# A change to a kernel

A Trainium2 kernel in raw Bass. Each change is traced through the code before it is run; then its result is given, and at the end why.

## The inputs

From the reference program:

~~~python
D_MODEL = 1024
BATCH = 1
SEQ = 256
DEPTH = 1
DEC_BATCH = 8
DEC_SEQ = 4
PAST_LEN = 2048
PAGE_SIZE = 128
A_HEADS = 8
A_HEAD_DIM = 64
A_WIDTH = A_HEADS * A_HEAD_DIM
DILATED = ((128, 1), (512, 4), (2048, 16))
WIN_MAX = max(w for w, _ in DILATED)
QB = 128
POOL_WINDOWS = (2, 4, 8, 16)
POOL_GROUPS = len(POOL_WINDOWS)
B_WIDTH = D_MODEL - A_WIDTH
POOL_GROUP_DIM = B_WIDTH // POOL_GROUPS
POOL_STATE = max(POOL_WINDOWS) - 1
MIX_IN = 3 * A_WIDTH + B_WIDTH
MIX_OUT = A_WIDTH + B_WIDTH
N_MEM = 256
X_HEADS = 4
X_HEAD_DIM = D_MODEL // X_HEADS
X_WIDTH = X_HEADS * X_HEAD_DIM
N_EXPERTS = 32
TOP_K = 4
D_FF = D_MODEL
SWIGLU_LIMIT = 7.0
SWIGLU_ALPHA = 1.702
MOE_BLOCK = 128
N_BUCKETS = 32
REL_MAX_DIST = WIN_MAX
RMS_EPS = 1e-6
NEG = -1e30
kernel_name = 'hybrid_dilated_pool_moe_decode_step'
_drawn_inputs = setup_inputs
def setup_inputs(seed: int = 0) -> dict:
    key = jax.random.key(seed)
    ks = iter(jax.random.split(key, 32))
    def nrm(shape, scale=1.0):
        return jax.random.normal(next(ks), shape, jnp.float32) * scale
    def gain(shape):
        return 1.0 + nrm(shape, 0.05)
    lb = min(WIN_MAX, PAST_LEN)
    return {
        'x_prompt': nrm((BATCH, SEQ, D_MODEL)),
        'x_sample': nrm((DEC_BATCH, DEC_SEQ, D_MODEL)),
        'cache_k_win': nrm((DEPTH, DEC_BATCH, lb, A_HEADS, A_HEAD_DIM)),
        'cache_v_win': nrm((DEPTH, DEC_BATCH, lb, A_HEADS, A_HEAD_DIM)),
        'state_pool': nrm((DEPTH, DEC_BATCH, POOL_STATE, B_WIDTH)),
        'cache_mem_k': nrm((DEPTH, DEC_BATCH, N_MEM, X_HEADS, X_HEAD_DIM)),
        'cache_mem_v': nrm((DEPTH, DEC_BATCH, N_MEM, X_HEADS, X_HEAD_DIM)),
        'mem_prompt': nrm((BATCH, N_MEM, D_MODEL)),
        'rel_bias': nrm((N_BUCKETS, A_HEADS), 0.5),
        'g_mix': gain((DEPTH, D_MODEL)),
        'w_in': nrm((DEPTH, D_MODEL, MIX_IN), D_MODEL ** -0.5),
        'w_pool': nrm((DEPTH, POOL_GROUPS, POOL_GROUP_DIM, POOL_GROUP_DIM), POOL_GROUP_DIM ** -0.5),
        'pool_scale': gain((DEPTH, B_WIDTH)),
        'w_out': nrm((DEPTH, MIX_OUT, D_MODEL), MIX_OUT ** -0.5),
        'g_mem': gain((DEPTH, D_MODEL)),
        'g_x': gain((DEPTH, D_MODEL)),
        'w_xq': nrm((DEPTH, D_MODEL, X_WIDTH), D_MODEL ** -0.5),
        'w_xk': nrm((DEPTH, D_MODEL, X_WIDTH), D_MODEL ** -0.5),
        'w_xv': nrm((DEPTH, D_MODEL, X_WIDTH), D_MODEL ** -0.5),
        'w_xo': nrm((DEPTH, X_WIDTH, D_MODEL), X_WIDTH ** -0.5),
        'g_ff': gain((DEPTH, D_MODEL)),
        'w_router': nrm((DEPTH, D_MODEL, N_EXPERTS), D_MODEL ** -0.5),
        'b_router': nrm((DEPTH, N_EXPERTS), 0.01),
        'w_gate_up': nrm((DEPTH, N_EXPERTS, D_MODEL, 2 * D_FF), D_MODEL ** -0.5),
        'b_gate_up': nrm((DEPTH, N_EXPERTS, 2 * D_FF), 0.01),
        'w_down': nrm((DEPTH, N_EXPERTS, D_FF, D_MODEL), D_FF ** -0.5),
        'b_down': nrm((DEPTH, N_EXPERTS, D_MODEL), 0.01),
        'g_final': gain((D_MODEL,)),
    }
def setup_inputs(seed=0):
    import zlib
    import numpy as np
    out = dict(_drawn_inputs(seed))
    spreads = {}
    factors = {'g_x': 3.142, 'b_gate_up': 8.0, 'b_down': 8.0}
    for name, (base, spread) in spreads.items():
        noise = np.random.default_rng([zlib.crc32(name.encode()), seed]).standard_normal(out[name].shape)
        drawn = base * np.exp(spread * noise) if base else spread * noise
        out[name] = __import__('jax').numpy.asarray(drawn.astype(out[name].dtype))
    for name, factor in factors.items():
        out[name] = (out[name] * factor).astype(out[name].dtype)
    return out
~~~

## The kernel

This version passes the check below. Parts that the changes do not touch are left out, as marked.

~~~python
import math
from contextlib import ExitStack
import concourse.bass as bass
import numpy as np
from concourse import mybir
P = 128
D = 1024
KC = D // P
SEQ, DEC_B, DEC_T = 256, 8, 4
NS = DEC_B * DEC_T
T = SEQ + NS
TOK = [(0, P), (P, P), (SEQ, NS)]
# ... lines 13 to 41 left out
def constants():
    dist = 255 - np.arange(TOEP)
    count = (dist <= 128).astype(int) + (dist % 4 == 0) + (dist % 16 == 0)
    ok = (dist >= 0) & (count > 0)
    toep = bias_rows(dist, np.where(ok, np.log(np.maximum(count, 1)), NEG))
# ... lines 47 to 55 left out
    qb, qt = np.arange(NS)[None, :] // DEC_T, np.arange(NS)[None, :] % DEC_T
    fresh_mask = np.where((kb == qb) & (kt <= qt), np.where(kt == qt, math.log(3.0), 0.0), NEG)
# ... lines 58 to 79 left out
def build(nc, i, o):
# ... lines 81 to 84 left out
    with ctx:
        def sb(name, shape, dt=f32):
            return ctx.enter_context(nc.sbuf_tensor(name, shape, dt))
        def sem(name):
            return ctx.enter_context(nc.semaphore(name))
# ... lines 90 to 141 left out
        before = mkTf[:, 256:384]
# ... lines 143 to 176 left out
        logit = att[:, 4096:4192].rearrange("p (t n) -> p t n", n=EXPERTS)
        top = att[:, 4192:4216].rearrange("p (t n) -> p t n", n=8)
        idxf = att[:, 4216:4240].rearrange("p (t n) -> p t n", n=8)
        gate = sb("gate", [P, 3, TOPK])
        hot = att[:, 4240:4624].rearrange("p (t k n) -> p t k n", k=TOPK, n=EXPERTS)
        msk = att[:, 4624:4720].rearrange("p (t n) -> p t n", n=EXPERTS)
        gmat = att[:, 4720:4816].rearrange("p (t n) -> p t n", n=EXPERTS)
        posn = att[:, 4816:4912].rearrange("p (t n) -> p t n", n=EXPERTS)
        prodr = att[:, 4912:5296].rearrange("p (t k n) -> p t k n", k=TOPK, n=EXPERTS)
        gT = att[0:EXPERTS, 5336:5336 + T]
        brow = att[:, 5632:5664]
        cntf = att[0:1, 5664:5665]
        table = att[:, 5760:5760 + 3 * NTAB].rearrange("p (t n) -> p t n", n=NTAB)
        expert1 = att[0:96, 6260:6260 + NTAB]
        parts = att[0:96, 6912:7936].bitcast(bf16)
        braw = att[0:96, 8000:10048]
        bdn = scr[0:EXPERTS, 0:D]
        onehot = att[:, 0:192].bitcast(bf16).rearrange("p (t n) -> p t n", n=2 * CAP)
        xe = [att[:, 8000 + 1024 * s:9024 + 1024 * s].rearrange("p (k n) -> p k n", n=2 * CAP) for s in range(2)]
        gc, uc, gu, sg = (att[:, 512 * s:512 * s + 512] for s in (1, 2, 3, 4))
        aT = att[:, 2560:3072].rearrange("p (j h n) -> p j h n", j=4, h=2)
        act_ = uc
        pick = att[0:96, 3776:3808].bitcast(bf16)
        gated = att[:, 3808:4192].rearrange("p (t n) -> p t n", n=2 * CAP)
        back = [att[:, 4240:4240 + T], att[:, 4912:4912 + T]]
        gfin = mvf[:, 0:D]
        taf, tbf = (a[:, :, :].rearrange("p k n -> p (k n)") for a in (ta, tb))
        xout = [wf[:, 4096 + D * t:4096 + D * t + D] for t in range(3)]
        ye = [tbf[:, 0:D], tbf[:, D:2 * D]]
        hparts = [mkTf[:, 512:2048].bitcast(bf16).rearrange("p (s n) -> p s n", n=D),
                  taf[:, 0:1536].bitcast(bf16).rearrange("p (s n) -> p s n", n=D)]
        hparts2 = mvf[0:96, 1024:1536].bitcast(bf16)
        rest = scr[:, D:2 * D]
        MROWS = [P, P, 3 * NS]
        TURN = 7
        bank = [ctx.enter_context(nc.psum_tensor(f"bank{b}", [P, 512], f32)) for b in range(8)]
        sx_bank = bank[7]
        jobs = []
        def add(*name):
            jobs.append(name)
        for t in range(3):
            for h in range(2):
                add("tr1", t, h)
        add("toep")
        for c in range(4):
            add("u", c)
        for c in range(3):
            add("qkv", 0, c)
        add("state"), add("qkv", 2)
        add("utp"), add("uts"), add("trq", 2), add("trk", 2), add("fresh", 0), add("fresh", 1), add("trq", 0), add("trk", 0)
        for c in range(3):
            add("qkv", 1, c)
# ... lines 229 to 235 stand in the diff
        FILL = {(b, lot): [] for b in range(DEC_B) for lot in range(2)}
        for t in range(2):
            for h in range(2):
                FILL[0, t].append(("trm", t, h))
        for n, (t, h) in enumerate([(0, 0), (0, 1), (1, 0), (1, 1)]):
            FILL[1 + n // 2, n % 2].append(("mk", t, h))
            FILL[3, n // 2].append(("trmk", t, h))
            FILL[3 + n, 1].append(("mv", t, h))
        for lot in range(2):
            for f in FILL[0, lot]:
                add(*f)
# ... lines 247 to 255 stand in the diff
                add(*f)
            add("qb", b, 3), add("o", b - 1), add("s", b, 0), add("s", b, 1)
# ... lines 258 to 265 stand in the diff
        add("pvt", DEC_B - 2), add("o", DEC_B - 1), add("out", 0, 0), add("out", 0, 1), add("pv", DEC_B - 1)
        add("out", 1, 0), add("out", 1, 1), add("pvt", DEC_B - 1), add("out", 2)
        for b in range(2):
            for m in range(2):
                add("trck", b, m, 0), add("trck", b, m, 1)
        for t in range(3):
            add("tr2", t, 0), add("tr2", t, 1)
        for c in range(8):
            add("xq", c)
        XUNITS = [(hp, qt) for hp in range(2) for qt in range(2)]
        CROSS = [("keys", 2), ("scores", 1), ("xs", 0), ("keys", 3), ("scores", 2), ("xs", 1), ("xpt", 0), ("keys", 4), ("scores", 3),
                 ("xo_", 0), ("keys", 5), ("scores", 4), ("xs", 2), ("xpt", 1), ("keys", 6), ("scores", 5), ("xo_", 1), ("keys", 7),
                 ("scores", 6), ("xs", 3), ("scores", 7), ("xpt", 2), ("xo_", 2)]
        for kind, n in CROSS:
            if kind == "keys":
                for m in range(2):
                    add("trck", n, m, 0), add("trck", n, m, 1)
            elif kind != "scores":
                add(kind, n)
        add("xpts"), add("xpt", 3), add("xo_", 3)
        for g in range(2):
            for h in range(2):
                add("pvx", g, h)
        for g in range(2):
# ... lines 290 to 296 stand in the diff
        bank_free = [sem(f"bank_free{b}") for b in range(TURN)]
        def place(name):
            n = number[name]
            return n % TURN, n // TURN
        def take(pe, *name):
            b, use = place(name)
            if use:
                pe.wait_ge(bank_free[b], use)
            return bank[b], bank_full[b]
        def product(eng, *name):
            b, use = place(name)
            eng.wait_ge(bank_full[b], use + 1)
            return bank[b], bank_free[b]
        def read_out(eng, *name):
            b, use = place(name)
            eng.wait_ge(bank_free[b], use + 1)
        loaded = {}
        def load(eng, name, out, in_):
            eng.dma_start(out, in_).then_inc(loaded[name], 16)
        for n in ("x0", "x1", "x2", "rel", "cbias", "cfresh", "cfirst", "ident", "before", "iota", "gcol", "wr",
                  "state", "wpool", "pscale", "toep", "mem", "expert", "diag", "xdiag", "braw0", "braw1", "braw2", "brow", "bdn",
                  "gfin", "anti"):
            loaded[n] = sem(f"loaded_{n}")
        gff_in = sem("gff_in")
        wide_in = [sem(f"wide_in{k}") for k in range(KC)]
        slim_in = [sem(f"slim_in{k}") for k in range(KC)]
        wide_used = sem("wide_used")
        w_read = sem("w_read")
        slim_used = sem("slim_used")
        out_used = sem("out_used")
        k_in = [sem("k_in0"), sem("k_in1")]
        v_in = sem("v_in")
        late_k, late_v = sem("late_k"), sem("late_v")
        ck_in = [sem(f"ck_in{s}") for s in range(4)]
        cv_in = [sem(f"cv_in{s}") for s in range(8)]
        toep_out = sem("toep_out")
        consts = sem("consts")
        cleared = sem("cleared")
        squares = sem("squares")
        normed = sem("normed")
        rb_rep = sem("rb_rep")
        rooted = sem("rooted")
        rdiag_in = sem("rdiag_in")
        front_full = sem("front_full")
        rrow_in = sem("rrow_in")
        pooled = sem("pooled")
        summed = sem("summed")
        expd = sem("expd")
        scaled = sem("scaled")
        scored = sem("scored")
        gmax = sem("gmax")
        shifted = sem("shifted")
        sexp = sem("sexp")
        zpart = sem("zpart")
        zall = sem("zall")
        prob = sem("prob")
        xs_part = sem("xs_part")
        xs_full = sem("xs_full")
        qm_in = sem("qm_in")
        xmax_in = sem("xmax_in")
        xexp = sem("xexp")
        xprob = sem("xprob")
        parts_in = sem("parts_in")
        qrows_in = sem("qrows_in")
        qparts_in = sem("qparts_in")
        toph = sem("toph")
        hots = sem("hots")
        gexp = sem("gexp")
        gmats = sem("gmats")
        most_in = sem("most_in")
        stored = {n: sem(f"stored_{n}") for n in ("copies", "kv", "pool", "mk", "mv", "y")}
        dve_done = sem("dve_done")
        act_done = sem("act_done")
        pool_done = sem("pool_done")
        onehot_in, pick_in, xe_in, xg_full, gc_in, uc_in, gu_in, sg_in, a_in, at_full, at_in, y_read = (
            sem(n) for n in ("onehot_in", "pick_in", "xe_in", "xg_full", "gc_in", "uc_in", "gu_in", "sg_in", "a_in", "at_full",
                             "at_in", "y_read"))
        gated_in, back_full, back_in, z_full, z_read = (sem(n) for n in ("gated_in", "back_full", "back_in", "z_full", "z_read"))
        xsum = sem("xsum")
        tall = sem("tall")
        hparts_in = sem("hparts_in")
        scale_in = sem("scale_in")
        rows_in = sem("rows_in")
        early_sum = sem("early_sum")
# ... lines 381 to 386 stand in the diff
        bank_z, bank_x = bank[5:7], bank[7]
        ROUTED = (0, 2, 1)
        BACK = [(0, 0), (2, None), (0, 1), (1, 0), (1, 1)]
        LAST = (2, 0, 1)
        KEEP = PAST - DEC_T
        pieces = []
        for b in range(DEC_B):
            for src, dst in (("cache_k_win", "k_win_sample"), ("cache_v_win", "v_win_sample")):
                for h in range(2):
                    pieces.append(tuple(ap.rearrange("s h d -> (s h d)").rearrange("(c j a n) -> c a j n", c=2, a=16, j=8)[h]
                                        for ap in (o[dst][0, b, 0:KEEP], i[src][0, b, DEC_T:PAST])))
        w_in = i["w_in"][0].rearrange("(k p) n -> k p n", p=P)
        def wch(name):
            return i[name][0].rearrange("(k p) n -> k p n", p=P)
        SLIM = ["w_xk", "w_xv", "w_out", "w_xq", "w_xo"]
        LEAVES = [0, 4, 1, 5, 2, 6, 3, 7]
        SLIM_LAST = [("mk", 1, 1), ("mv", 1, 1), ("out", 2), ("xq", 7), None]
        ident_rows, second_rows = i["c_ident"], i["x_prompt"][0, P:2 * P, :]
        block = ctx.enter_context(nc.Block())
        @block.sync
        def _(sp):
            for t in (0, 2):
                t0, n = TOK[t]
                src = i["x_prompt"][0, t0:t0 + n, :] if t < 2 else i["x_sample"].rearrange("b t d -> (b t) d")
                load(sp, f"x{t}", x[0:n, t, :], src)
            load(sp, "gcol", gcol[:, :, :], i["g_all"])
            load(sp, "rel", rb[0:BUCKETS, :], i["rel_bias"])
            load(sp, "cbias", cb[:, 0:TOEP + 6 * P + 4 * NS], i["c_bias"])
            for k in range(KC):
                sp.dma_start(wide[:, k, :], w_in[k]).then_inc(wide_in[k], 16)
            load(sp, "cfresh", fmask[:, :], i["c_fresh"])
            load(sp, "state", state, i["state_pool"][0].rearrange("b s d -> (b s) d"))
            load(sp, "cfirst", bs, i["c_first"])
            load(sp, "wpool", wpool, i["w_pool"][0].rearrange("g c e -> c g e"))
            load(sp, "pscale", pscale[:, :], i["pool_scale_col"])
            load(sp, "iota", iota[:, :], i["c_iota"])
            def copy(n):
                for _ in range(n):
                    dst, src = pieces.pop(0)
                    sp.dma_start(dst, src).then_inc(stored["copies"], 16)
            def slim_first(ks):
                for k in ks:
                    sp.dma_start(slim[:, k, :], wch("w_xk")[k]).then_inc(slim_in[k], 16)
            def slim_round(r):
                if r and r != 3:
                    b, use = place(SLIM_LAST[r - 1])
                    sp.wait_ge(bank_full[b], use + 1)
                src = wch(SLIM[r])
                for n, k in enumerate(LEAVES if r == 3 else range(KC)):
                    if r == 3:
                        sp.wait_ge(out_used, n // 2 + 1)
                    sp.dma_start(slim[:, k, :], src[k]).then_inc(slim_in[k], 16)
            def window(dst, cache, b, s):
                src = cache[0, b]
                sp.dma_start(dst[:, 0:4, :], src[PAST - 512:PAST].rearrange("(p t) h d -> p t (h d)", p=P)).then_inc(s, 16)
                far = src.rearrange("(p t) h d -> p t (h d)", p=P)[0:96, 0:4, :].rearrange("(g r) t n -> r g t n", r=3)
                for r in range(3):
                    sp.dma_start(dst[r:P:4, 4:8, :], far[r]).then_inc(s, 16)
            sp.wait_ge(cleared, 1)
            src = i["cache_k_win"][0, 0]
            sp.dma_start(near_first, src[PAST - 512:PAST].rearrange("(p t) h d -> p t (h d)", p=P)).then_inc(k_in[0], 16)
            far = src.rearrange("(p t) h d -> p t (h d)", p=P)[0:96, 0:4, :].rearrange("(g r) t n -> r g t n", r=3)
            for r in range(3):
                sp.dma_start(far_first[r:P:4], far[r]).then_inc(k_in[0], 16)
            b, use = place(("tr1", 2, 1))
            sp.wait_ge(bank_full[b], use + 1)
            sp.wait_ge(squares, 3)
            load(sp, "mem", hn[:, 0:2, :], i["mem_prompt"][0].rearrange("(p t) d -> p t d", p=P))
            load(sp, "diag", own, i["c_diag"])
            load(sp, "anti", anti, i["c_anti"])
            copy(COPIES.pop(0))
            sp.wait_ge(toep_out, 16)
            sp.wait_ge(squares, 5)
            skew = bass.AP(toep_dram.tensor, 0, [[1, P], [TOEP, HEADS], [1, SEQ]])
            load(sp, "toep", bias, skew)
            slim_first(range(6))
            copy(COPIES.pop(0))
            sp.wait_ge(w_read, 3)
            window(kwin[1], i["cache_k_win"], 1, k_in[1])
            sp.wait_ge(w_read, 5)
            window(kwin[0], i["cache_k_win"], 2, k_in[0])
            sp.wait_ge(w_read, 7)
            window(vwin, i["cache_v_win"], 0, v_in)
            sp.wait_ge(scored, 1)
            slim_first(range(6, KC))
            copy(COPIES.pop(0))
            for b in range(1, DEC_B):
# ... lines 474 to 486 stand in the diff
                sp.dma_start(dst, i[name][0, b].rearrange("(p m) h d -> p m (h d)", p=P)).then_inc(s, 16)
            for b in range(4):
                cache_mem(cmem[b], "cache_mem_k", b, ck_in[b])
            copy(COPIES.pop(0))
            slim_round(3)
            bb, use = place(("pvt", DEC_B - 1))
            sp.wait_ge(bank_full[bb], use + 1)
            for b in range(4):
                cache_mem(cmem[4 + b], "cache_mem_v", b, cv_in[b])
            for s in range(3):
                load(sp, f"braw{s}", braw[32 * s:32 * s + 32, :], i["b_gate_up"][0])
            bb, use = place(("tr2", 1, 1))
            sp.wait_ge(bank_full[bb], use + 1)
            load(sp, "xdiag", xown, i["c_xdiag"])
            for b in range(4, DEC_B):
                bb, use = place(("trck", b - 4, 1, 1))
                sp.wait_ge(bank_full[bb], use + 1)
                cache_mem(cmem[b - 4], "cache_mem_k", b, ck_in[b - 4])
                if b == 5:
                    copy(COPIES.pop(0))
            slim_round(4)
            for b in range(4, DEC_B):
                bb, use = place(("trck", b, 1, 1))
                sp.wait_ge(bank_full[bb], use + 1)
                cache_mem(cmem[b - 4], "cache_mem_v", b, cv_in[b])
            copy(COPIES.pop(0))
            b, use = place(("xo_", 3))
            sp.wait_ge(bank_full[b], use + 1)
            load(sp, "before", before, i["c_before"])
            load(sp, "wr", wr, i["w_router"][0].rearrange("(p k) n -> p k n", k=KC))
            copy(COPIES.pop(0))
            b, use = place(("pvxt", 1))
            sp.wait_ge(bank_full[b], use + 1)
            load(sp, "bdn", bdn, i["b_down"][0])
            load(sp, "brow", brow, bass.AP(i["b_router"].tensor, 0, [[0, P], [1, EXPERTS]]))
            load(sp, "expert", expert1, i["c_expert"])
            sp.wait_ge(stored["mv"], 16)
            load(sp, "gfin", gfin, i["g_final_rows"])
            def gate_up(e, c):
                rows = i["w_gate_up"][0, e].rearrange("e d n -> (e d) n") if not isinstance(e, int) else i["w_gate_up"][0, e]
                return rows.rearrange("(p k) n -> p k n", k=KC)[:, 2 * c:2 * c + 2, :]
            def down(e, h):
                rows = i["w_down"][0, e].rearrange("e d n -> (e d) n") if not isinstance(e, int) else i["w_down"][0, e]
                return rows[512 * h:512 * h + 512, :].rearrange("(p j) n -> p j n", j=4)
            def step0():
                sp.wait_ge(wide_used, 8)
                for c in range(4):
                    sp.dma_start(wide[:, 2 * c:2 * c + 2, :], gate_up(0, c)).then_inc(wide_in[2 * c], 16)
                copy(COPIES.pop(0))
                for h in range(2):
                    sp.wait_ge(slim_used, 4 * h + 4)
                    sp.dma_start(slim[:, 4 * h:4 * h + 4, :], down(0, h)).then_inc(slim_in[4 * h], 16)
# ... lines 539 to 546 left out
            copy(len(pieces))
# ... lines 548 to 645 left out
        def _(act):
# ... lines 647 to 717 left out
            def unit_pt(u):
                w = 2 * P * (UNITS[u][1] + 1)
                ps, s = product(act, "pt", u)
# ... lines 721 to 833 left out
            read_out(act, "xo", 0, 0), read_out(act, "xo", 0, 1)
            root(16, P, x[:, 0, :], hn[:, 0, :])
            read_out(act, "xo", 2)
# ... lines 837 to 845 left out
            read_out(act, "xo", 1, 1)
            A(hn[:, 1, 512:D], x[:, 1, 512:D], ACT.Square, accum_out=meansq[:, 17:18]).then_inc(early_sum, 1)
            read_out(act, "xo", 1, 0)
# ... lines 849 to 895 left out
        def _(dve):
# ... lines 897 to 902 left out
            def inverse_root(col, n, count):
                dve.wait_ge(squares, count)
# ... lines 905 to 911 left out
            def norm(col, n, src, dst, count):
                inverse_root(col, n, count)
# ... lines 914 to 980 left out
            def logits(u):
                hp, qt = UNITS[u]
                nk = P * (qt + 1)
                if u >= 2:
                    b_, use = place(("pt", u - 2))
# ... lines 986 to 1022 left out
            def row(b, t):
                kw, pd = kwin[b % 2], prod if b else prod_first
                ps, s = product(dve, "qb", b, t)
                if b:
                    pair = kw[:, 0:8, :].rearrange("p (k s) n -> p k s n", k=2)[:, :, t, :]
                    V.tensor_tensor(pd[:, 0:2, :], pair, ps[:, :].unsqueeze(1).broadcast_to([P, 2, AW]), ALU.mult)
                    if t == 0:
                        dve.wait_ge(late_k, b + 1)
                    V.tensor_tensor(pd[:, 2, :], kw[:, 8, :], ps[:, :], ALU.mult).then_inc(s, 1)
                else:
                    V.tensor_tensor(pd[:, 0, :], near_first[:, t, :], ps[:, :], ALU.mult)
                    V.tensor_tensor(pd[:, 1, :], far_first[:, t, :], ps[:, :], ALU.mult)
                    if t == 0:
                        dve.wait_ge(late_k, 1)
                    V.tensor_tensor(pd[:, 2, :], late_first, ps[:, :], ALU.mult).then_inc(s, 1)
                read_out(dve, "qb", b, t)
                link(V.tensor_reduce(S_[b % 2][:, :, t, :], pd.rearrange("p k (h d) -> p k h d", d=HD), AX.X, ALU.add))
# ... lines 1040 to 1052 left out
            for t in range(DEC_T):
                row(0, t)
# ... lines 1055 to 1060 left out
            row(1, 0), shift(0)
            logits(0)
            for b in range(1, DEC_B):
# ... lines 1064 to 1067 left out
                for t in range(0 if b > 1 else 1, DEC_T):
                    row(b, t)
# ... lines 1070 to 1151 left out
            def largest(t):
                n = TOK[t][1]
                ps, s = product(dve, "route", t)
                V.scalar_tensor_tensor(out=logit[0:n, t, :], in0=ps[0:n, 0:EXPERTS], scalar=stat[0:n, 16 + t:17 + t], in1=brow[0:n, :],
                                       op0=ALU.mult, op1=ALU.add).then_inc(s, 1)
                read_out(dve, "route", t)
# ... lines 1158 to 1163 left out
            def slots(t):
                n = TOK[t][1]
                ps, s = product(dve, "pos", t)
                V.tensor_copy(posn[0:n, t, :], ps[0:n, 0:EXPERTS]).then_inc(s, 1)
                read_out(dve, "pos", t)
# ... lines 1169 to 1173 left out
            def scale_of(t, n, count):
                inverse_root(16 + t, n, count)
                dve.sem_inc(scale_in, 1)
            def gained_half(h):
                for kh in range(2):
                    ps, s = product(dve, "tr3", 1, h, kh)
# ... lines 1180 to 1191 left out
            residual("xo", 0)
            scale_of(0, P, 9)
            residual("xo", 2)
            gained("tr3", tb, gff, (0,))
            scale_of(2, NS, 10)
            residual("xo", 1, (1,))
# ... lines 1198 to 1201 left out
            gained("tr3", tb, gff, (2,))
            largest(2)
            gained_half(1)
            residual("xo", 1, (0,))
# ... lines 1206 to 1224 left out
            ps, s = product(dve, "count")
# ... lines 1226 to 1317 left out
        def _(pe):
            M = nc.tensor.matmul
            TR = nc.tensor.transpose
            def transposes(name, count, tiles=(0, 1, 2)):
                for t in tiles:
                    t0, n = TOK[t]
                    pe.wait_ge(normed, count + t)
# ... lines 1325 to 1412 left out
            def row(b, t):
                ps, s = take(pe, "qb", b, t)
                r = DEC_T * b + t
                M(ps[:, :], rowsel[:, r:r + 1].broadcast_to([96, P]), qparts, start=True, stop=True).then_inc(s, 1)
            ROWS_AT = {0: (0, 1), 2: (2,), 3: (3,)}
            tk = [take(pe, "qkv", 1, c) for c in range(3)]
            for k in range(KC):
# ... lines 1420 to 1425 left out
                for t in ROWS_AT.get(k, ()):
                    pe.wait_ge(qparts_in, 1)
                    row(0, t)
            row(1, 0), row(1, 1)
# ... lines 1430 to 1440 left out
            def turned(u):
                hp, qt = UNITS[u]
                pe.wait_ge(scaled, u + 1)
                ps, s = take(pe, "pt", u)
# ... lines 1445 to 1449 left out
            def unit_values(u):
                hp, qt = UNITS[u]
                read_out(pe, "pt", u)
# ... lines 1453 to 1481 left out
                        if k == KC - 1:
                            ins.then_inc(tk[h][1], 1)
            round_ = [1]
            def fill(name):
                kind, t, h = name
                if kind == "trm":
                    ps, s = take(pe, *name)
                    for c in range(4):
                        ins = TR(ps[:, P * c:P * c + P], hn[:, t, 512 * h + P * c:512 * h + P * c + P], ident[:, :])
                    ins.then_inc(s, 1)
                elif kind in ("mk", "mv"):
                    if h == 0:
                        read_out(pe, "trm", t, 0), read_out(pe, "trm", t, 1)
                    ps, s = take(pe, *name)
                    for k in range(KC):
                        if t == 0 and h == 0:
                            pe.wait_ge(slim_in[k], 16 if kind == "mk" else 32)
                        ins = M(ps[:, :], ta[:, k, P * t:P * t + P], slim[:, k, 512 * h:512 * h + 512], start=k == 0, stop=k == KC - 1)
                    ins.then_inc(s, 1)
                else:
                    read_out(pe, "mk", t, h)
                    ps, s = take(pe, *name)
                    for c in range(4):
                        ins = TR(ps[:, P * c:P * c + P], hn[:, t, 512 * h + P * c:512 * h + P * c + P], ident[:, :])
                    ins.then_inc(s, 1)
            def values(b):
                pe.wait_ge(prob, b + 1)
                pe.wait_ge(v_in, 64 * (b + 1))
                ps, s = take(pe, "pv", b)
                flat = pr[:, :, :, :].rearrange("p k t h -> p k (t h)")
                for k, kind in enumerate((0, 1, 2, 3)):
                    if kind == 2:
                        pe.wait_ge(late_v, b + 1)
                    for t in range(DEC_T):
                        g = slice(32 * t, 32 * t + 32)
                        if kind == 3:
                            ins = M(ps[g, :], flat[0:NS, 3, :], vn[0:NS, 2, :], start=False, stop=True, tile_position=(0, 32 * t))
                        else:
                            ins = M(ps[g, :], flat[:, kind, :], vwin[:, 8 if kind == 2 else 4 * kind + t, :], start=k == 0, stop=False)
                ins.then_inc(s, 1)
            def turn_values(b):
                read_out(pe, "pv", b)
                ps, s = take(pe, "pvt", b)
                for c in range(4):
                    ins = M(ps[:, 4 * c:4 * c + 4], kept[:, P * c:P * c + P], own[:, AW:AW + DEC_T], start=True, stop=True)
                ins.then_inc(s, 1)
            for lot in range(2):
                for f in FILL[0, lot]:
                    fill(f)
            pe.wait_ge(loaded["wpool"], 16)
            for g in range(4):
                pe.wait_ge(pooled, g + 1)
# ... lines 1534 to 1541 stand in the diff
                for f in FILL[b, 0]:
                    fill(f)
                row(b, 3)
                unit_values(b - 1)
                scores(b)
# ... lines 1547 to 1554 stand in the diff
            turn_values(DEC_B - 2)
            unit_values(DEC_B - 1)
            round_[0] = 3
            read_out(pe, "o", DEC_B - 1)
            rows_times("out", 0, tb, P, 0)
            values(DEC_B - 1)
            rows_times("out", 1, tb, P, P)
            turn_values(DEC_B - 1)
            read_out(pe, "pvt", DEC_B - 1)
            rows_times("out", 2, tb, NS, SEQ)
            def turn_keys(b):
                pe.wait_ge(ck_in[b % 4], 16 * (b // 4 + 1))
                for m in range(2):
                    for h in range(2):
                        ps, s = take(pe, "trck", b, m, h)
                        for c in range(4):
                            ins = TR(ps[:, P * c:P * c + P], cmem[b % 4][:, m, 512 * h + P * c:512 * h + P * c + P], ident[:, :])
                        ins.then_inc(s, 1)
            turn_keys(0), turn_keys(1)
            transposes("tr2", 2)
            for t in range(3):
                read_out(pe, "tr2", t, 0), read_out(pe, "tr2", t, 1)
            for c in range(8):
                ps, s = take(pe, "xq", c)
                for k in range(KC):
                    if c == 0:
                        pe.wait_ge(slim_in[k], 64)
                    ins = M(ps[:, 0:T], slim[:, k, P * c:P * c + P], ta[:, k, :], start=k == 0, stop=k == KC - 1)
                ins.then_inc(s, 1)
            def cross_scores(b):
                for m in range(2):
                    read_out(pe, "trck", b, m, 0), read_out(pe, "trck", b, m, 1)
                for c in range(2):
                    for h in range(XH):
                        q0 = QB * (2 * h + c) + NS * b
                        ins = M(sx_bank[32 * h:32 * h + 32, 0:NMEM], qm[:, q0:q0 + 32], ktm[b % 2][:, 2 * h + c, :],
                                start=b == 0 and c == 0, stop=b == DEC_B - 1 and c == 1)
                ins.then_inc(xs_full if b == DEC_B - 1 else xs_part, 1)
            def xscores(u):
                hp, qt = XUNITS[u]
                ps, s = take(pe, "xs", u)
                for h in range(2):
                    for c in range(2):
                        k = 2 * (2 * hp + h) + c
                        ins = M(ps[:, 256 * h:256 * h + 256], tb[:, k, P * qt:P * qt + P], mkT[:, k, :], start=c == 0, stop=c == 1)
                ins.then_inc(s, 1)
            def xturned(u):
                pe.wait_ge(scaled, 9 + u)
                ps, s = take(pe, "xpt", u)
                for h in range(2):
                    for c in range(2):
                        z = P * (2 * h + c)
                        ins = TR(ps[:, z:z + P], lg[u % 2][:, h, P * c:P * c + P], ident[:, :])
# ... lines 1608 to 1636 left out
            ins.then_inc(s, 1)
            xturned(3)
            xvalues(3)
            read_out(pe, "xpts")
            for g in range(2):
                tk = [take(pe, "pvx", g, h) for h in range(2)]
                for h in range(2):
                    for m in range(2):
                        for r in range(4):
                            b = 4 * g + r
                            if h == 0 and m == 0:
                                pe.wait_ge(cv_in[b], 16)
                            v = cmem[4 + b if b < 4 else b - 4]
                            ins = M(tk[h][0][32 * r:32 * r + 32, :], pxT[:, m, b, :], v[:, m, 512 * h:512 * h + 512], start=m == 0, stop=m == 1)
                    ins.then_inc(tk[h][1], 1)
            pe.wait_ge(loaded["xdiag"], 16)
            for g in range(2):
                read_out(pe, "pvx", g, 0), read_out(pe, "pvx", g, 1)
                ps, s = take(pe, "pvxt", g)
                for c in range(KC):
                    ins = M(ps[:, 16 * c:16 * c + 16], xkept[g][:, P * c:P * c + P], xown[:, D:D + 16], start=True, stop=True)
                ins.then_inc(s, 1)
            b_, use = place(("pvxt", 1))
            pe.wait_ge(bank_full[b_], use + 1)
            pe.sem_inc(wide_used, 8)
            read_out(pe, "pvxt", 1)
            round_[0] = 5
            for u in range(4):
                read_out(pe, "xo_", u)
            def turned_rows(t):
                t0, n = TOK[t]
                src = x[0:n, t, :].rearrange("n (p k) -> n k p", k=KC)
                for h in range(2):
                    ps, s = take(pe, "tr3", t, h)
                    for c in range(4):
                        ins = TR(ps[:, P * c:P * c + n], src[:, 4 * h + c, :], ident[0:n, 0:n])
                    ins.then_inc(s, 1)
            def turned_half(h):
                src = x[:, 1, :].rearrange("n (p k) -> n k p", k=KC)
                for kh in range(2):
                    ps, s = take(pe, "tr3", 1, h, kh)
                    for c in range(4):
                        rows = src[:, 4 * kh + c, 64 * h:64 * h + 64]
                        out = ps[64 * h:64 * h + 64, P * c:P * c + P]
                        ins = M(out, rows, ident[:, :], start=True, stop=True) if h else TR(out, rows, ident[:, :])
                    ins.then_inc(s, 1)
            def route(t):
                t0, n = TOK[t]
                read_out(pe, "tr3", t, 0), read_out(pe, "tr3", t, 1)
                ps, s = take(pe, "route", t)
                for k in range(KC):
                    ins = M(ps[0:n, 0:EXPERTS], tb[:, k, t0:t0 + n], wr[:, k, :], start=k == 0, stop=k == KC - 1)
# ... lines 1689 to 1699 stand in the diff
                    ins = M(tk[0][:, :], ta[:, k, P:2 * P], slim[:, k, 512 * h:512 * h + 512], start=k == 0, stop=k == KC - 1)
                    if k == KC - 1:
                        ins.then_inc(tk[1], 1)
                    elif h == 0:
                        ins.then_inc(slim_used, 1)
            def position(t):
                n = TOK[t][1]
                at = ROUTED.index(t)
                pe.wait_ge(hots, at + 1)
                ps, s = take(pe, "pos", t)
                for t_ in ROUTED[:at]:
                    m = TOK[t_][1]
                    M(ps[0:n, 0:EXPERTS], ones[0:m, 0:n], msk[0:m, t_, :], start=t_ == 0, stop=False)
                M(ps[0:n, 0:EXPERTS], before[0:n, 0:n], msk[0:n, t, :], start=at == 0, stop=True).then_inc(s, 1)
            rows_times("xo", 0, ta, P, 0)
            rows_times("xo", 2, ta, NS, SEQ)
            read_out(pe, "xo", 0, 0), read_out(pe, "xo", 0, 1)
            turned_rows(0)
            tile1 = {1: take(pe, "xo", 1, 1)}
            half_times(1, range(KC))
            pe.wait_ge(loaded["wr"], 16)
            route(0)
            read_out(pe, "xo", 2)
            turned_rows(2)
            tile1[0] = take(pe, "xo", 1, 0)
            half_times(0, range(KC // 2))
            route(2)
            read_out(pe, "xo", 1, 1)
            turned_half(1)
            pe.wait_ge(loaded["before"], 16)
            position(0)
            half_times(0, range(KC // 2, KC))
# ... lines 1732 to 1742 stand in the diff
            for t, (t0, n) in enumerate(TOK):
                ins = M(ps[0:1, 0:EXPERTS], ones[0:n, 0:1], msk[0:n, t, :], start=t == 0, stop=t == 2)
            ins.then_inc(s, 1)
            def gather(n, half, bk=bank_x):
                for k in range(4 * half, 4 * half + 4):
                    c = 2 * CAP * (k % 4)
                    for t in range(2):
                        for s in range(3):
                            M(bk[:, c:c + 2 * CAP], hparts[t][:, s, P * k:P * k + P], onehot[:, t, :], start=t == 0 and s == 0, stop=False)
                    ins = M(bk[:, c:c + 2 * CAP], hparts2[:, P * k:P * k + P], onehot[0:96, 2, :], start=False, stop=True)
                ins.then_inc(xg_full, 1)
            pe.wait_ge(hparts_in, 1)
            pe.wait_ge(onehot_in, 2)
            pe.wait_ge(bf_in, 5)
            gather(0, 0)
            for name in jobs[-TURN:]:
                read_out(pe, *name)
            pe.wait_ge(bf_in, 6)
            gather(0, 1, bank_t)
            pe.wait_ge(parts_in, 1)
            half = [slice(0, CAP), slice(CAP, 2 * CAP)]
            def give_back(pair, q, buf, first=False):
                t, h = BACK[q]
                t0, m = TOK[t]
                if q == 0 and first:
                    pe.wait_ge(gt_in, 1)
                    pe.wait_ge(loaded["bdn"], 16)
                elif q == 0:
                    pe.wait_ge(back_in, pair + 1)
                    pe.wait_ge(y_read, 2 * pair + 3)
                if q != 1:
                    pe.wait_ge(z_read, 5 * (pair + 1) + max(q, 1))
                for h in ([h] if t < 2 else range(2)):
                    out = bank_z[q % 2][:, :] if t < 2 else bank_z[q % 2][NS * h:NS * h + NS, :]
                    if first:
                        ins = M(out, gT[:, t0:t0 + m], bdn[:, 512 * h:512 * h + 512], start=True, stop=True)
                    else:
                        ins = M(out, back[buf][:, t0:t0 + m], ye[buf][:, 512 * h:512 * h + 512], start=True, stop=True)
                ins.then_inc(z_full, 1)
            def step_(n, i, pair, first=False):
                buf = 1 - i // 2
                pe.wait_ge(pick_in, n + 1)
                for q, bk in enumerate((bank_g, bank_u)):
                    for h in range(2):
                        c = D * q + 512 * h
                        M(bk[half[h], :], pick, parts[:, c:c + 512], start=True, stop=False)
                pe.wait_ge(xe_in, 1 if first and i == 0 else n + 2)
                rows = xe[i // 2][:, :, CAP * (i % 2):CAP * (i % 2) + CAP]
                for k in range(KC):
                    if k == 4 and first and i == 0:
                        pe.wait_ge(xe_in, 2)
                    if k % 2 == 0:
# ... lines 1795 to 1869 left out
    ins = {n: nc.dram_tensor(f"in_{n}", a.shape, _mybir.dt.from_np(a.dtype), kind="ExternalInput").ap() for n, a in arrays.items()}
# ... lines 1871 to 1874 left out
~~~

## The check

Each version is built for the chip and then run in the instruction-level simulator with its race detector on. The run must end, and the outputs must be finite and agree with the reference within bounds. A version can fail by a data race, a semaphore race, a deadlock, NaN or inf, wrong values, a read of memory that it has not written, or a refusal by the build. The simulator fills memory that was never written with NaN and refuses most reads of bytes that still belong to an earlier tile.

## Change 1, to the kernel above

~~~diff
--- before.py
+++ after.py
@@ -229,7 +229,8 @@
         for t in range(DEC_T):
             add("qb", 0, t)
         add("qb", 1, 0), add("qb", 1, 1), add("trq", 1), add("trk", 1)
-        COPIES = [4, 1, 3, 1, 2, 2, 2, 2, 2, 2, 3, 2, 2, 2]
+        COPIES = [4, 1, 3, 2, 2, 3, 2, 2, 2]
+        STEP_COPIES = {1: (1, 1), 2: (1, 0), 4: (1, 1), 5: (1, 0), 6: (1, 1)}
         ROUND_AT = {3: 1, 7: 2}
         UNITS = [(hp, qt) for hp in range(4) for qt in range(2)]
         add("s", 0, 0), add("s", 0, 1)
@@ -247,9 +248,7 @@
         for g in range(4):
             add("pool", g)
         for b in range(1, DEC_B):
-            if b == 1:
-                add("qb", b, 2)
-            add("pt", b - 1)
+            add("qb", b, 2), add("pt", b - 1)
             if b >= 2:
                 add("pvt", b - 2)
             for f in FILL[b, 0]:
@@ -258,8 +257,6 @@
             if b + 1 < DEC_B:
                 add("qb", b + 1, 0), add("qb", b + 1, 1)
             add("pv", b - 1)
-            if b + 1 < DEC_B:
-                add("qb", b + 1, 2)
             for f in FILL[b, 1]:
                 add(*f)
         add("pt", DEC_B - 1)
@@ -290,7 +287,7 @@
             add("pvxt", g)
         add("xo", 0, 0), add("xo", 0, 1), add("xo", 2), add("tr3", 0, 0), add("tr3", 0, 1), add("xo", 1, 1), add("route", 0)
         add("tr3", 2, 0), add("tr3", 2, 1), add("xo", 1, 0), add("route", 2), add("tr3", 1, 1, 0), add("tr3", 1, 1, 1), add("pos", 0)
-        add("route", 1), add("pos", 2), add("tr3", 1, 0, 0), add("tr3", 1, 0, 1), add("pos", 1), add("count")
+        add("tr3", 1, 0, 0), add("tr3", 1, 0, 1), add("route", 1), add("pos", 2), add("pos", 1), add("count")
         number = {name: n for n, name in enumerate(jobs)}
         assert len(number) == len(jobs)
         bank_full = [sem(f"bank_full{b}") for b in range(TURN)]
@@ -381,6 +378,7 @@
         early_root = sem("early_root")
         bf_in = sem("bf_in")
         left_in = sem("left_in")
+        upper_in = sem("upper_in")
         gt_full, gt_in = sem("gt_full"), sem("gt_in")
         fin = sem("fin")
         bank_g, bank_u, bank_t, bank_b, bank_y = bank[0:5]
@@ -474,13 +472,14 @@
                 if 1 < b < DEC_B - 1:
                     sp.wait_ge(scored, b)
                     window(kwin[(b + 1) % 2], i["cache_k_win"], b + 1, k_in[(b + 1) % 2])
+                ahead, behind = STEP_COPIES.get(b, (0, 0))
+                copy(ahead)
                 if b in ROUND_AT:
                     slim_round(ROUND_AT[b])
                 bb, use = place(("pv", b - 1))
                 sp.wait_ge(bank_full[bb], use + 1)
                 window(vwin, i["cache_v_win"], b, v_in)
-                if b not in ROUND_AT:
-                    copy(COPIES.pop(0))
+                copy(behind)
             copy(COPIES.pop(0))
             sp.wait_ge(scored, DEC_B)
             def cache_mem(dst, name, b, s):
@@ -1534,8 +1533,7 @@
                 ps, s = take(pe, "pool", g)
                 M(ps[:, 0:T], wpool[:, g, :], dT[:, g, :], start=True, stop=True).then_inc(s, 1)
             for b in range(1, DEC_B):
-                if b == 1:
-                    row(b, 2)
+                row(b, 2)
                 turned(b - 1)
                 if b >= 2:
                     turn_values(b - 2)
@@ -1547,8 +1545,6 @@
                 if b + 1 < DEC_B:
                     row(b + 1, 0), row(b + 1, 1)
                 values(b - 1)
-                if b + 1 < DEC_B:
-                    row(b + 1, 2)
                 for f in FILL[b, 1]:
                     fill(f)
             turned(DEC_B - 1)
@@ -1689,11 +1685,12 @@
                 ins.then_inc(s, 1)
             def route_half(h):
                 read_out(pe, "tr3", 1, h, 0), read_out(pe, "tr3", 1, h, 1)
+                if h == 0:
+                    pe.wait_ge(upper_in, 1)
                 for k in range(KC):
                     ins = M(route1[0][:, 0:EXPERTS], tb[64 * h:64 * h + 64, k, P:2 * P], wr[64 * h:64 * h + 64, k, :],
                             start=h == 1 and k == 0, stop=h == 0 and k == KC - 1)
-                if h == 0:
-                    ins.then_inc(route1[1], 1)
+                ins.then_inc(route1[1] if h == 0 else upper_in, 1)
             def half_times(h, ks):
                 tk = tile1[h]
                 for k in ks:
@@ -1732,11 +1729,11 @@
             b_, use = place(("xo", 1, 0))
             pe.wait_ge(bank_full[b_], use + 1)
             pe.sem_inc(slim_used, 1)
+            read_out(pe, "xo", 1, 0)
+            turned_half(0)
             route1 = take(pe, "route", 1)
             route_half(1)
             position(2)
-            read_out(pe, "xo", 1, 0)
-            turned_half(0)
             route_half(0)
             position(1)
             ps, s = take(pe, "count")
~~~

### Trace

1. The hunks in order.
 - `COPIES` drops from 14 to 9 entries and `STEP_COPIES` is new. Both count DRAM copies on `stored["copies"]`.
 - Job list: `("qb", b, 2)` now opens every step b = 1..7, before `pt`. The entry after `pv` is gone. This changes bank numbers mod 7.
 - Job list tail: `tr3 1 0 0/1` now stand before `route 1`, `pos 2`.
 - New semaphore `upper_in`.
 - SP loop: `copy(ahead)` before `slim_round`, `copy(behind)` after the V window.
 - PE loop: `row(b, 2)` at the head, and `row(b + 1, 2)` removed after `values(b - 1)`.
 - `route_half`: h=1 increments `upper_in`, and h=0 waits for 1.
 - PE tail: `read_out xo 1 0` and `turned_half(0)` precede `take route 1`.

2. Does `COPIES.pop(0)` run out? The printed pops outside the b loop are: after anti, after `slim_first(range(6))`, after `slim_first(range(6, KC))`, after the loop, after four `cache_mem`, at b == 5, after the cv loads, after wr, and in step0. That is 9. The old loop popped at b = 1, 2, 4, 5, 6, giving 14, which equals the old list. The new list has 9.
 Totals: old 30, new 21 + 2+1+2+1+2 = 29. `pieces` has 8·2·2 = 32, and `copy(len(pieces))` takes what is left. No copy has a wait or an SBUF operand, so moving one reorders nothing that matters.

3. PE takes against job numbers in the loop. The step b list is qb b2, pt b-1, pvt b-2, FILL[b,0], qb b3, o b-1, s b0, s b1, qb b+1 0, qb b+1 1, pv b-1, FILL[b,1]. The PE issues row(b,2), turned, turn_values, fill, row(b,3), unit_values, scores, rows 0 and 1, values, fill. The orders agree at b=1. At b=7 no next rows appear in either, and `pt 7` follows. Since `take` waits `bank_free[b] >= use`, a job needs the job seven back to be freed.

4. Can the later row(b+1,2) close a cycle with the Vector engine?
 - b=3: FILL[3,1] is mv00, trmk10, trmk11. Back from qb 4 2: trmk11, trmk10, mv00, pv2, qb41, qb40, s31. It now needs s 3 1 freed.
 - b=4: FILL[4,1] is mv01. Back: mv01, pv3, qb51, qb50, s41, s40, o3. It needs o 3 freed. Steps 1, 2, 5 and 6, with one fill each, are alike.
 The code that frees `s` and `o` is left out, but the old order bounds it. There trmk11 waited on s31 and mv01 on o3, both ahead of row(b+1,3) on the PE. So those frees could not need row(b+1,3).
 The DVE runs `for t in range(0 if b > 1 else 1, DEC_T): row(b, t)`, and the lines after it are left out. The frees of `s` and `o` in question belong to step b, so they likely do not need the rows of step b+1. The only new work ahead of row(b+1,2) is the fill, which the PE already had to pass before row(b+1,3). No cycle appears.

5. Other edges around the fills. (mv,0,0) in step 3 waits `slim_in[k]` for 32. SP issues that in round 1 at b=3, after `bank_full` of (mk,1,1), which the PE issues in step 2. Before that SP waits `scored` 3, which concerns rows of b=2, all issued at or before step 2. Round 2 at b=7 waits for (mv,1,1), issued at the end of PE step 6 before row(7,2). The V window of b waits pv b-1, which does not follow row(b+1,2). All of these can be satisfied.

6. Data read by row: `rowsel` and `qparts`, a broadcast matmul with start and stop. The move is only later, still in product order for DVE (row b+1 t=0,1,2,3), and `kwin` reloads still wait on `scored`. That leaves the K window reuse as it was.

7. Tail numbering, counted from xo 0 0 = 0: xo01 1, xo2 2, tr300 3, tr301 4, xo11 5, route0 6, tr320 7, tr321 8, xo10 9, route2 10, t110 11, t111 12, pos0 13, t100 14, t101 15, route1 16, pos2 17, pos1 18, count 19. The PE takes t100, t101, route1, pos2, pos1, count in that order.
 Needs: t100←tr320, t101←tr321, route1←xo10, pos2←route2, pos1←t110, count←t111. The DVE frees these in `gained("tr3", ..., (2,))`, `largest(2)`, `gained_half(1)` and `residual("xo", 1, (0,))`, all ahead of the left-out part.
 If the hidden part does `slots(2)` before `gained_half(0)`, the PE still reaches position(2), because nothing before it waits for the tr3 1 0 read. The opposite order works too. position(2) waits `hots` 2, and it did so in the old order without needing tr3 1 0.

8. `turned_half(0)` reads columns 0..511 of x row tile 1. `read_out(pe, "xo", 1, 0)` still stands directly before it. Its h=0 branch uses TR into partitions 0..63 of two banks freed by the tile 2 reads.

9. Two row tiles into one bank. `route_half(1)` uses K rows 64..127 and `route_half(0)` rows 0..63, both into route 1's bank. The Trainium skill's PSUM page says that TensorE writes from different row tiles into one bank × quadrant collide if concurrent. Formerly the intervening turned_half(0) and its `read_out` by DVE supplied the wait. Now DVE may have read tr3 1 0 before route_half(1) finished, so that protection is gone. Its replacement: `ins.then_inc(route1[1] if h == 0 else upper_in, 1)` sits on the k=7 matmul of h=1, and matmuls complete in order. `pe.wait_ge(upper_in, 1)` stands before the first h=0 matmul. One increment meets one wait, with no clear. `bank_full` of route 1 is still raised once, by h=0.

10. Accumulation: start is true only at h=1, k=0, and stop at h=0, k=7. position(2) in between writes pos 2's bank, so the bits of route 1 survive. The wr and tb rows are matched per half, and `read_out tr3 1 0` precedes h=0.

11. route 1 reuses xo 1 0's bank. Its reader is the DVE residual, and the take waits for that. ACT's Square reads x, not PSUM. `jobs[-TURN:]` is still the same seven names over seven banks, so later fixed use of banks 0..6 is covered. The printed semaphores come to about 155, and one more likely fits.

12. Weighing. No fault was found. The riskiest new access is route_half(0) writing the bank of route_half(1) from another row tile, closed by `pe.wait_ge(upper_in, 1)`. The second risk is a cycle through the later row(b+1,2), of which step 4 found none. What remains is the left-out DVE, ACT and GpSimd code. The forecast is a pass.

Verdict before the run: it passes the check (chance of passing: 88 in 100).

### Result

The version passed the check.

## Why change 1 passed

A near version failed with a data race:

~~~text
PsumBankConflict: PSUM bank conflict (core 0): PE WRITE(bank5) and the earlier PE WRITE(bank5) both use PSUM bank 5, partitions 0-31, and nothing orders them: the earlier instruction is PE instruction #1088 and engine PE is only synchronized with PE instructions through #1080. PSUM collision: two Tensor Engine matmuls from different row tiles (stationary operands at SBUF partitions 64 and 0, tiling mode 64x128) write the same PSUM bank quadrant (partitions 0-127 and 0-127) without ordering. The PE array runs different row tiles of one tiling mode concurrently; on trn2 this is NRT error 1004 (PSUM_COLLISION) at 4 or more fp32 columns per matmul and silently wrong sums at 1-2 columns.
[cut]
~~~

From that version to this one:

~~~diff
--- before.py
+++ after.py
@@ -379,4 +379,5 @@
         bf_in = sem("bf_in")
         left_in = sem("left_in")
+        upper_in = sem("upper_in")
         gt_full, gt_in = sem("gt_full"), sem("gt_in")
         fin = sem("fin")
@@ -1685,9 +1686,10 @@
             def route_half(h):
                 read_out(pe, "tr3", 1, h, 0), read_out(pe, "tr3", 1, h, 1)
+                if h == 0:
+                    pe.wait_ge(upper_in, 1)
                 for k in range(KC):
                     ins = M(route1[0][:, 0:EXPERTS], tb[64 * h:64 * h + 64, k, P:2 * P], wr[64 * h:64 * h + 64, k, :],
                             start=h == 1 and k == 0, stop=h == 0 and k == KC - 1)
-                if h == 0:
-                    ins.then_inc(route1[1], 1)
+                ins.then_inc(route1[1] if h == 0 else upper_in, 1)
             def half_times(h, ks):
                 tk = tile1[h]
~~~

The place most likely to break is bank reuse inside one accumulation. `route_half(1)` feeds `tb[64:128]` and `wr[64:128]`, `route_half(0)` feeds partitions 0 to 63, and both write `route1[0]`. In the kernel before the change, `turned_half(0)` stood between them. The `read_out` of `("tr3", 1, 0, ...)` at the head of `route_half(0)` therefore waited for a reader of matmuls issued after `route_half(1)`, and matmuls complete in order. With `turned_half(0)` moved ahead, that wait proves nothing about `route_half(1)`.

The near version shows this. PE is synchronized through #1080, the clashing write is #1088, and the stationary partitions are 64 and 0 on bank 5. The eight ids after #1080 fit the KC = 8 matmuls of `route_half(1)`; the message names no call, so that pairing is likely rather than stated.

Here `ins.then_inc(route1[1] if h == 0 else upper_in, 1)` marks the last upper matmul and `pe.wait_ge(upper_in, 1)` holds the first lower one. One increment meets one wait.

The deciding rule, that different row tiles of one tiling mode must not write one bank quadrant unordered, is in the message and in the Trainium skill's PSUM page, which agree.

The trace in hindsight. The forecast was right. Step 9 decided it: it found that the moved `turned_half(0)` removed the old ordering and that `upper_in` replaces it, which is the near version's fault. On recount, 9 outside pops, totals 30 and 29, 32 pieces, the tail numbers 0 to 19 and the seven-back jobs of step 4 all hold. Step 4 leaned on left-out code that frees `s` and `o`, bounded by the old order; step 7 left the hidden `slots(2)` order open and step 11 gave only an approximate semaphore count. The pass settles those doubts for the build and the simulator; a chip run is not run.

To carry over. When work is moved out from between two matmul groups that accumulate into one PSUM bank from different row tiles, check whether its read-back was what ordered them, and look for a completion wait on the first group's last matmul before the second group's first.
